# A change to a kernel

A Trainium2 kernel in raw Bass. Each change is traced through the code before it is run; then its result is given, and at the end why.

## The inputs

From the reference program:

~~~python
D_MODEL = 1024
BATCH = 1
SEQ = 1024
DEPTH = 1
CONV_WIDTH = D_MODEL
CONV_K = 3
N_Q_HEADS = 16
N_KV_HEADS = 4
HEAD_DIM = 64
ATTN_WIDTH = N_Q_HEADS * HEAD_DIM
KV_WIDTH = N_KV_HEADS * HEAD_DIM
WINDOW = 128
BLOCK = 128
N_BRANCHES = 2
EPS = 1e-6
NEG_INF = -1e30
IN_SIZES = (CONV_WIDTH, CONV_WIDTH, CONV_WIDTH, CONV_WIDTH,
            ATTN_WIDTH, KV_WIDTH, KV_WIDTH, ATTN_WIDTH,
            N_BRANCHES * D_MODEL)
IN_COLS = sum(IN_SIZES)
SPLIT_POINTS = tuple(int(c) for c in np.cumsum(IN_SIZES)[:-1])
N_MIXERS = 2
N_ATTN_LAYERS = (DEPTH + N_MIXERS - 1) // N_MIXERS
N_SSM_LAYERS = DEPTH // N_MIXERS
ATTN_HEAD_DIM = 64
ATTN_HEADS = D_MODEL // ATTN_HEAD_DIM
Q_BLOCK = 128
SSM_EXPAND = 2
SSM_D_INNER = SSM_EXPAND * D_MODEL
SSM_HEAD_DIM = 64
SSM_HEADS = SSM_D_INNER // SSM_HEAD_DIM
SSM_GROUPS = 8
SSM_STATE = 128
SSM_CONV = 4
SSM_CHUNK = 128
SSM_XBC = SSM_D_INNER + 2 * SSM_GROUPS * SSM_STATE
FFN_DIM = 2816
FFN_CONV = 3
PLE_DIM = 256
LN_EPS = 1e-5
def setup_inputs(seed=0):
    out = dict(first_inputs(seed))
    for name, value in second_inputs(seed + 1).items():
        if name != "x":
            out[name + "_2"] = value
    return out
def setup_inputs(seed=0):
    import zlib
    import numpy as np
    out = dict(_drawn_inputs(seed))
    spreads = {}
    factors = {'q_norm_g': 8.0,
     'k_norm_g': 8.0,
     'sinks': 200.0,
     'gate_b': 8.0,
     'ln_mix_b_2': 2.84,
     'ffn_conv_b_2': 8.0,
     'ln_ffn_b_2': 2.953,
     'ple_b_gate_2': 23.955}
    for name, (base, spread) in spreads.items():
        noise = np.random.default_rng([zlib.crc32(name.encode()), seed]).standard_normal(out[name].shape)
        drawn = base * np.exp(spread * noise) if base else spread * noise
        out[name] = __import__('jax').numpy.asarray(drawn.astype(out[name].dtype))
    for name, factor in factors.items():
        out[name] = (out[name] * factor).astype(out[name].dtype)
    return out
~~~

## The kernel

This version passes the check below. Parts that the changes do not touch are left out, as marked.

~~~python
from contextlib import ExitStack
import numpy as np
import concourse.bass as bass
import concourse.mybir as mybir
F32 = mybir.dt.float32
F32R = mybir.dt.float32r
ALU = mybir.AluOpType
ACT = mybir.ActivationFunctionType
AX = mybir.AxisListType.X
P = 128
D = 1024
S = 1024
KT = D // P
HALF = 512
# ... lines 15 to 18 left out
FT = FFN // P
NGRP = FT // 2
PLE_KT = 2
NEG = -1e30
SCALE = DH ** -0.5
ALPHA = 2.0 ** 0.25
# ... lines 25 to 28 left out
U_PAIR = U_SWA + 5
U_AOUT = U_PAIR + 3 * NPAIR - 1
U_OUT = U_AOUT + KT
# ... lines 32 to 42 stand in the diff
O_PLE = T_FFN + 4 * NGRP
O_GATE = O_PLE + KT
C_NORM = 0
C_CONV = C_NORM + KT
C_QG = C_CONV + 3 * KT
C_KG = C_QG + 1
C_GATEB = C_KG + 1
C_FCW = C_GATEB + 2 * KT
C_FCB = C_FCW + 3 * FT
C_LN1G = C_FCB + FT
C_LN1B = C_LN1G + KT
C_LN2G = C_LN1B + KT
C_LN2B = C_LN2G + KT
C_PLEB = C_LN2B + KT
C_BF = C_PLEB + KT
C_SINK = C_BF + 1
# ... lines 59 to 65 stand in the diff
        self.sq = sem(n + "_sq")
        self.sq_used = sem(n + "_sq_used")
        self.std = sem(n + "_std")
        self.rstd = sem(n + "_rstd")
        self.y = sem(n + "_y")
        self.yb = sem(n + "_yb")
        self.hi = sem(n + "_hi")
        self.lo = sem(n + "_lo")
# ... lines 74 to 94 left out
        self.hi = sem(n + "_hi")
        self.lo = sem(n + "_lo")
# ... lines 97 to 110 left out
def build(nc, xT, weights, cols, pT, out, t_scr, g_scr, c_scr):
    ctx = ExitStack()
    with ctx:
# ... lines 114 to 128 left out
        feat_mean = fixed("feat_mean", [P, P], F32)
        cst = fixed("cst", [P, N_COLS], F32)
        eps_rms = fixed("eps_rms", [P, 1], F32)
        eps_ln = fixed("eps_ln", [P, 1], F32)
# ... lines 133 to 139 left out
        a_hi = fixed("a_hi", [P, KT, S], F32R)
        a_lo_at = top[0]
        a_lo = fixed("a_lo", [P, KT, S], F32R)
        b_hi_at = top[0]
        b_hi = fixed("b_hi", [P, KT, S], F32R)
        b_lo_at = top[0]
        b_lo = fixed("b_lo", [P, KT, S], F32R)
        over_at = top[0]
        def overlay(at, *specs):
            top[0] = at
# ... lines 150 to 156 stand in the diff
        cv_v, cv_u, cv_y, cv_g, cv_o = overlay(over_at, ("cv_v", [P, S], F32), ("cv_u", [P, S + 2], F32),
                                               ("cv_y", [P, S], F32), ("cv_g", [P, S], F32), ("cv_o", [P, S], F32))
        mix_y, mix_g, mix_t = overlay(over_at, ("mix_y", [P, S], F32), ("mix_g", [P, S], F32), ("mix_t", [P, S], F32))
        def psum(name, n):
            return ctx.enter_context(nc.psum_tensor(name, [P, n], F32))
        bank = [psum(f"bank{h}", HALF) for h in range(2)]
        score = [psum(f"score{s}", S) for s in range(2)]
        flip = psum("flip", HALF)
        pv = psum("pv", HALF)
        down_bank = [[score[h][:, m * HALF:(m + 1) * HALF] for m in range(2)] for h in range(2)]
# ... lines 167 to 184 left out
        x_in0, x_in1, x_sum = overlay(over_at + 20 * 1024, ("x_in0", [P, S], F32), ("x_in1", [P, S], F32),
                                      ("x_sum", [P, S], F32))
        fq_hi0, fq_lo0, fk_hi0, fk_lo0, fq_hi1, fq_lo1, fk_hi1, fk_lo1 = overlay(
            a_lo_at, *((f"f{x}_{part}{t}", [P, S], F32R) for t in range(2) for x in ("q", "k") for part in ("hi", "lo")))
        f_hi, f_lo = ((fq_hi0, fk_hi0), (fq_hi1, fk_hi1)), ((fq_lo0, fk_lo0), (fq_lo1, fk_lo1))
        (f_o,) = overlay(a_hi_at, ("f_o", [P, KT, S], F32))
        fv, fp0, fp1, fp2, fp_hi, fp_lo, fc0, fc1, f_fold, f_raw = overlay(
            over_at, ("fv", [P, NB, 2, P], F32R), ("fp0", [P, S], F32), ("fp1", [P, S], F32),
# ... lines 193 to 200 stand in the diff
            ("g_sig", [P, S], F32), ("g_out", [P, S], F32))
        def sem(name):
            return ctx.enter_context(nc.semaphore(name))
        cols_in = sem("cols_in")
# ... lines 205 to 207 left out
        w_lo = sem("w_lo")
        tile_done = [sem(f"tile_done{h}") for h in range(2)]
        tile_out = [sem(f"tile_out{h}") for h in range(2)]
        n0, n1, n2 = NormSemaphores(sem, "n0"), NormSemaphores(sem, "n1"), NormSemaphores(sem, "n2")
        sw, fx = AttentionSemaphores(sem, "sw"), AttentionSemaphores(sem, "fx")
        conv_step = sem("conv_step")
        conv_o = sem("conv_o")
# ... lines 215 to 223 left out
        x_in = [sem(f"x_in_{s}") for s in range(2)]
# ... lines 225 to 229 left out
        z_part = sem("z_part")
        ffn_pad = sem("ffn_pad")
        up_conv = sem("up_conv")
        up_gelu = sem("up_gelu")
        up_prod = sem("up_prod")
        up_hi = sem("up_hi")
        up_lo = sem("up_lo")
        down_out = [sem(f"down_out{h}") for h in range(2)]
        z_alpha = sem("z_alpha")
        p_in = sem("p_in")
        ple_hi = sem("ple_hi")
        ple_lo = sem("ple_lo")
# ... lines 242 to 250 left out
        def hs(h):
            return slice(h * HALF, (h + 1) * HALF)
        def col(c):
            return cst[:, bass.ds(c, 1)] if not isinstance(c, int) else cst[:, c:c + 1]
        @block.sync
        def _(sp):
# ... lines 257 to 263 left out
        def _(pool):
# ... lines 265 to 279 left out
            pool.wait_ge(const_made, 10)
            nc.gpsimd.tensor_scalar(ident_r[:], ident[:], 1.0, 1.0, ALU.mult, ALU.mult).then_inc(const_made, 1)
            nc.gpsimd.tensor_scalar(mask_r[:], mask_f[:], 1.0, 1.0, ALU.mult, ALU.mult).then_inc(const_made, 1)
# ... lines 283 to 292 stand in the diff
                    src = raw[b][:].rearrange("p (k c) -> p k c", c=P)
# ... lines 294 to 338 stand in the diff
                    for h in range(2):
# ... lines 340 to 358 stand in the diff
            def flip_v(at, dst, src, h, ready):
                pe.wait_ge(tile_out[h], ready)
                for b in range(4):
                    last = nc.tensor.transpose(dst[:, b * P:(b + 1) * P],
                                               src[:, (4 * h + b) * P:(4 * h + b + 1) * P], ident[:])
                last.then_inc(at.v_flip, 1)
            def part(u, t, slot, h, k, hi, lo):
# ... lines 366 to 372 left out
                for j, (ws, a) in enumerate(((whi, hi), (whi, lo), (wlo, hi))):
                    last = nc.tensor.matmul(bank[0][:], ws[slot][:, k, :], a[:, k, hs(h)],
# ... lines 375 to 464 left out
            def forget_pair(it, pp, fills):
# ... lines 466 to 520 left out
                for s in range(NST):
# ... lines 522 to 525 left out
                        for i in range(8 * (s // 3) + (0, 3, 6)[s % 3], 8 * (s // 3) + (3, 6, 8)[s % 3]):
                            forget_part(it if pp == 0 else it + 1, 1 - pp, i)
# ... lines 528 to 536 stand in the diff
            with pe.Fori(0, KT) as j:
                for c, (hi, lo) in enumerate(((b_hi, b_lo), (a_hi, a_lo))):
                    tile(j * 2 + (U_MIX + c), j * 2 + (U_MIX + c), c, hi, lo)
            for c in range(5):
                u = U_SWA + c
                tile(u, u, u % 2, a_hi, a_lo)
# ... lines 543 to 566 left out
            tile(U_F, U_F, U_F % 2, b_hi, b_lo)
            for i in range(40):
                forget_part(0, 0, i)
            with pe.Fori(0, NPAIR // 2 - 1) as it:
                for pp in range(2):
                    forget_pair(it, pp, True)
            for pp in range(2):
# ... lines 574 to 584 stand in the diff
            def down(u, group, parity, seen):
# ... lines 586 to 632 stand in the diff
                    nc.scalar.activation(dst[:, hs(h)], bank[h][:], ACT.Copy).then_inc(tile_out[h], 1)
            def v_hi(at, v, src, h, n):
                act.wait_ge(at.v_flip, n + 1)
                nc.scalar.activation(v[:, 4 * h:4 * h + 4, :, 0:DH],
                                     src.rearrange("p (b h d) -> p b h d", h=2, d=DH), ACT.Copy).then_inc(at.v_hi, 1)
            def raw_and_square(src, t, n, h, raw, square):
                act.wait_ge(tile_done[h], t + 1)
                nc.scalar.activation(raw[:, hs(h)], src[:], ACT.Copy).then_inc(tile_out[h], 1)
                act.wait_ge(tile_out[h], t + 1)
# ... lines 642 to 653 left out
            def window_pair(it, pp):
# ... lines 655 to 659 left out
                def expo(s):
# ... lines 661 to 663 left out
                    for j in range(4):
                        cols = slice(j * 2 * P, (j + 1) * 2 * P)
                        one = slice(4 * (s % 2) + j, 4 * (s % 2) + j + 1)
                        nc.scalar.activation(sp[s % 2][:, cols], score[s % 2][:, cols], ACT.Exp, bias=neg_max[:, one],
                                             scale=SCALE, accum_out=row_sum[:, one]).then_inc(sw.exp, 1)
# ... lines 669 to 731 left out
            def forget_pair(it, pp, fills):
# ... lines 733 to 740 left out
                def normalise(s):
                    w = (STEPS[s][1] + 1) * P
                    act.wait_ge(fx.inv, st + (s + 1))
                    nc.scalar.activation(fp[s % 3][:, 0:w], fp[s % 3][:, 0:w], ACT.Copy,
                                         scale=row_inv[:, s % 4:s % 4 + 1]).then_inc(fx.prob, 1)
# ... lines 746 to 760 left out
                for s in range(NST):
# ... lines 762 to 769 left out
                    if s % 4 == 3:
                        act.wait_ge(fx.o, gr + s // 4)
                        act.wait_ge(fx.pv, it * 16 + (8 * pp + (s + 1) // 2))
                        nc.scalar.activation(f_fold[0:DH, :], pv[DH:P, :], ACT.Copy).then_inc(fx.fold, 1)
# ... lines 774 to 783 stand in the diff
                for h in range(2):
# ... lines 785 to 790 stand in the diff
                copy_tile(mix_y, j * 2 + U_MIX)
                for h in range(2):
                    act.wait_ge(tile_done[h], j * 2 + (U_MIX + 2))
                    settle()
                    nc.scalar.activation(mix_g[:, hs(h)], bank[h][:], ACT.Sigmoid,
                                         bias=col(j + C_GATEB)).then_inc(tile_out[h], 1)
# ... lines 797 to 863 left out
            for h in range(2):
                act.wait_ge(tile_done[h], U_F + 1)
                nc.scalar.activation(fp0[0:16, hs(h)], bank[h][0:16, :], ACT.Identity,
                                     bias=cst[0:16, C_BF:C_BF + 1]).then_inc(tile_out[h], 1)
# ... lines 868 to 881 left out
            with act.Fori(0, NPAIR // 2 - 1) as it:
                for pp in range(2):
                    forget_pair(it, pp, True)
            for pp in range(2):
                forget_pair(NPAIR // 2 - 1, pp, pp == 0)
# ... lines 887 to 910 stand in the diff
                    up(it * 24 + (T_FFN + 4 + 12 * g), it * 4 + (2 * g + 2), (g + 1) % 2)
            act.wait_ge(up_lo, 2 * FT)
            for k in range(PLE_KT):
                act.dma_start(p_raw[:, k, :], pT[k, :, :]).then_inc(p_in, 16)
# ... lines 915 to 923 stand in the diff
                        act.wait_ge(g_done, 2 * j - 1 + h)
                    act.wait_ge(tile_done[h], T_GATE + j + 1)
                    nc.scalar.activation(g_sig[:, hs(h)], bank[h][:], ACT.Sigmoid, bias=col(C_PLEB + j)).then_inc(tile_out[h], 1)
                act.wait_ge(g_sum, 2 * j + 2)
                act.dma_start(out[j, :, :], g_out[:]).then_inc(out_stored, 16)
            act.wait_ge(out_stored, 16 * KT)
        @block.vector
# ... lines 931 to 952 stand in the diff
                                dst[:, 4 * h:4 * h + 4, :, 0:DH].bitcast(F32), ALU.subtract).then_inc(at.v_lo, 1)
            def normed(n, gain, raw, square):
                dve.wait_ge(sw.q_rstd, n * 2 + 2)
                v.scalar_tensor_tensor(raw[:], raw[:], col(gain), square[:], ALU.mult, ALU.mult).then_inc(sw.q_n, 1)
            def normed_lo(n, hi, lo, raw):
                dve.wait_ge(sw.q_hi, n + 1)
                v.tensor_tensor(lo[:], raw[:], hi[:].bitcast(F32), ALU.subtract).then_inc(sw.q_lo, 1)
# ... lines 960 to 1023 left out
            def forget_pair(it, pp, fills):
                st, ch, gr = it * (2 * NST) + pp * NST, it * (2 * NCH) + pp * NCH, it * 8 + 4 * pp
                following = (it, 1) if pp == 0 else (it + 1, 0)
                def maxima(s):
# ... lines 1028 to 1035 left out
                    v.tensor_tensor_reduce(out=fp[s % 3][:, 0:w], in0=score[s % 2][:, 0:w], in1=fc[hh][:, 0:w],
                                           scale=SCALE, scalar=-3.0e38, op0=ALU.subtract, op1=ALU.max,
# ... lines 1038 to 1056 left out
                for s in range(NST):
# ... lines 1058 to 1065 left out
                    if s % 4 == 3:
                        hh, qb = STEPS[s]
                        dve.wait_ge(fx.fold, gr + (s // 4 + 1))
                        v.tensor_tensor(f_o[hh * DH:(hh + 1) * DH, it * 2 + pp, hs(qb // 4)], pv[0:DH, :],
# ... lines 1070 to 1077 stand in the diff
                    dve.wait_ge(tile_out[h], i * 4 + 1)
                    dve.wait_ge(tile_done[h], i * 4 + 2)
                    v.tensor_tensor(cv_u[:, 2 + h * HALF:2 + (h + 1) * HALF], bank[h][:], cv_v[:, hs(h)],
                                    ALU.mult).then_inc(tile_out[h], 1)
                for h in range(2):
                    dve.wait_ge(tile_out[h], i * 4 + 2)
                v.tensor_scalar(cv_y[:], cv_u[:, 0:S], col(i * 3 + C_CONV), None, ALU.mult).then_inc(conv_step, 1)
# ... lines 1085 to 1156 left out
            with dve.Fori(0, NPAIR // 2 - 1) as it:
# ... lines 1158 to 1160 left out
                forget_pair(NPAIR // 2 - 1, pp, pp == 0)
            for j in range(NPAIR):
                dve.wait_ge(fx.o_hi, j + 1)
# ... lines 1164 to 1183 stand in the diff
                    dve.wait_ge(tile_out[h], before + (2 * c + 2))
                v.tensor_scalar(up_y[:], up_g[:, 0:S], col(f * 3 + C_FCW), col(f + C_FCB), ALU.mult,
                                ALU.add).then_inc(up_conv, 1)
                for k in (1, 2):
                    dve.wait_ge(up_conv, f * 3 + k)
                    v.scalar_tensor_tensor(up_y[:], up_g[:, k:k + S], col(f * 3 + (C_FCW + k)), up_y[:], ALU.mult,
                                           ALU.add).then_inc(up_conv, 1)
            def gated(n, c, parity):
                f = n + c
                dve.wait_ge(up_gelu, f + 1)
                for h in range(2):
                    v.tensor_tensor(up_o[:, hs(h)], up_y[:, hs(h)], up_u[:, hs(h)], ALU.mult).then_inc(up_prod, 1)
                for h in range(2):
                    dve.wait_ge(up_hi, f * 2 + (h + 1))
                    v.tensor_tensor(a_lo[:, 2 * parity + c, hs(h)], up_o[:, hs(h)],
                                    a_hi[:, 2 * parity + c, hs(h)].bitcast(F32), ALU.subtract).then_inc(up_lo, 1)
            def down(t, m):
# ... lines 1201 to 1208 stand in the diff
            dve.wait_ge(z_alpha, KT)
            with dve.Fori(0, (NGRP - 1) // 2) as it:
                for g in range(2):
                    n = it * 4 + (2 * g + 2)
                    before = it * 8 + (T_FFN + 4 + 4 * g)
                    t = it * 24 + (T_FFN + 8 + 12 * g)
                    convolved(before, n, 0)
                    gated(n, 0, (g + 1) % 2)
                    convolved(before, n, 1)
                    for m in range(2):
                        down(t, m)
                    gated(n, 1, (g + 1) % 2)
# ... lines 1221 to 1239 stand in the diff
                for h in range(2):
                    dve.wait_ge(tile_out[h], O_GATE + j + 1)
                    v.tensor_tensor(g_out[:, hs(h)], ple[:, j, hs(h)], g_sig[:, hs(h)], ALU.mult).then_inc(g_done, 1)
                for h in range(2):
                    dve.wait_ge(g_done, 2 * j + h + 1)
                    v.tensor_tensor(g_out[:, hs(h)], g_out[:, hs(h)], z[:, j, hs(h)], ALU.add).then_inc(g_sum, 1)
def lay_out(a):
    a = {k: np.asarray(v) for k, v in a.items()}
    def units(w):
        n = w.shape[1] // P
        return w.reshape(KT, P, n, P).transpose(2, 1, 0, 3).reshape(n, P, KT * P)
# ... lines 1251 to 1261 left out
    seq = []
    for i in range(KT):
        seq += [v_c[i], c_c[i], b_c[i], z_c[i]]
    for i in range(KT):
        seq += [conv_out[i], g_a[i]]
    seq += [k[0], k[1], q[0], v[0], v[1]]
    for p in range(NPAIR):
        seq += ([q[p + 1]] if p + 1 < NPAIR else []) + [z_a[p], g_b[p]]
    seq += [*attn_out, *w_out]
    w2 = a["attn_w_in_2"][0]
    seq += [*units(np.pad(w2[:, 3 * D:], ((0, 0), (0, P - 2 * NPAIR))))]
# ... lines 1273 to 1279 stand in the diff
    for n in range(NGRP):
        seq += [u[2 * n], g[2 * n], u[2 * n + 1], g[2 * n + 1]]
        if n:
            seq += [*down[n - 1]]
    seq += [*down[-1], *quarters(a["ple_w_proj_2"][0]), *units(a["ple_w_gate_2"][0])]
    weights = np.stack(seq)
    assert weights.shape[0] == U_END
# ... lines 1287 to 1316 left out
~~~

## The check

Each version is built for the chip and then run in the instruction-level simulator with its race detector on. The run must end, and the outputs must be finite and agree with the reference within bounds. A version can fail by a data race, a semaphore race, a deadlock, NaN or inf, wrong values, a read of memory that it has not written, or a refusal by the build. The simulator fills memory that was never written with NaN and refuses most reads of bytes that still belong to an earlier tile.

## Change 1, to the kernel above

~~~diff
--- before.py
+++ after.py
@@ -32,11 +32,12 @@
 U_F = U_OUT + KT
 U_FOX = U_F + 1
 U_FOUT = U_FOX + 3 * NPAIR
-U_FFN = U_FOUT + KT
+U_FFN = U_FOUT + 2 * KT
 U_PLE = U_FFN + 6 * NGRP
 U_GATE = U_PLE + 2
 U_END = U_GATE + KT
-T_FFN = U_FFN
+T_FOUT = U_FOUT
+T_FFN = T_FOUT + KT
 T_PLE = T_FFN + 12 * NGRP
 T_GATE = T_PLE + KT
 T_END = T_GATE + KT
@@ -59,7 +60,7 @@
 N_COLS = C_SINK + 2 * NPAIR
 class NormSemaphores:
     def __init__(self, sem, n):
-        self.x_in = sem(n + "_x_in")
+        self.x_in = [sem(f"{n}_x_in{h}") for h in range(2)]
         self.acc = sem(n + "_acc")
         self.mean = sem(n + "_mean")
         self.centred = sem(n + "_centred")
@@ -150,7 +151,7 @@
             made = [fixed(*x) for x in specs]
             assert top[0] <= total, (top[0], total)
             return made
-        z, sq0, sq1, nrm, acc = overlay(over_at, ("z", [P, KT, S], F32), ("sq0", [P, S], F32), ("sq1", [P, S], F32),
+        z, sq0, sq1, nrm, acc = overlay(over_at, ("z", [P, KT, S], F32), ("sq0", [P, HALF], F32), ("sq1", [P, HALF], F32),
                                         ("nrm", [P, S], F32), ("acc", [P, S], F32))
         sq = [sq0, sq1]
         (mask_f,) = overlay(b_hi_at, ("mask_f", [P, 3 * P], F32))
@@ -193,8 +194,9 @@
             ("fp2", [P, S], F32), ("fp_hi", [P, NB, 2, P], F32R), ("fp_lo", [P, NB, 2, P], F32R), ("fc0", [P, S], F32), ("fc1", [P, S], F32),
             ("f_fold", [P, HALF], F32), ("f_raw", [P, S], F32))
         fp, fc = (fp0, fp1, fp2), (fc0, fc1)
-        _, up_u, up_g, up_y, up_o = overlay(over_at, ("z_again", [P, KT, S], F32), ("up_u", [P, S], F32),
-                                            ("up_g", [P, S + 2], F32), ("up_y", [P, S], F32), ("up_o", [P, S], F32))
+        *_, up_y, up_o, up_u, up_g = overlay(
+            over_at, ("z_again", [P, KT, S], F32), ("sq_again", [P, 2 * HALF], F32), ("up_y", [P, S], F32),
+            ("up_o", [P, S], F32), ("up_u", [P, S], F32), ("up_g", [P, S + 2], F32))
         (ple,) = overlay(b_hi_at, ("ple", [P, KT, S], F32))
         p_raw, p_hi, p_lo, g_sig, g_out = overlay(
             b_lo_at, ("p_raw", [P, PLE_KT, S], F32), ("p_hi", [P, PLE_KT, S], F32R), ("p_lo", [P, PLE_KT, S], F32R),
@@ -283,10 +285,10 @@
             nc.gpsimd.memset(eps_rms[:], RMS_EPS).then_inc(const_made, 1)
             nc.gpsimd.memset(eps_ln[:], LN_EPS).then_inc(const_made, 1)
             settle = settler(pool)
-            def split(u, slot, freed):
+            def split(u, slot, done, freed):
                 for b in range(2):
-                    if freed is not None and b == 0:
-                        pool.wait_ge(tile_done[1], freed)
+                    if done is not None and b == 0:
+                        pool.wait_ge(done, freed)
                     pool.wait_ge(raw_in[b], u * 16 + 16)
                     settle()
                     hi, lo = whi[slot][:, 4 * b:4 * b + 4, :], wlo[slot][:, 4 * b:4 * b + 4, :]
@@ -294,45 +296,46 @@
                     nc.gpsimd.tensor_scalar(hi, src, 1.0, 1.0, ALU.mult, ALU.mult).then_inc(w_hi, 1)
                     pool.wait_ge(w_hi, u * 2 + (b + 1))
                     nc.gpsimd.tensor_tensor(lo, src, hi.bitcast(F32), ALU.subtract).then_inc(w_lo, 1)
-            split(0, 0, None)
-            split(1, 1, None)
-            assert (U_FFN + 4 - 2) % 2 == 1
-            with pool.Fori(0, (U_FFN + 4 - 3) // 2) as it:
+            split(0, 0, None, 0)
+            split(1, 1, None, 0)
+            assert (U_FOUT + 2 - 2) % 2 == 1
+            with pool.Fori(0, (U_FOUT - 1) // 2) as it:
                 for c in range(2):
-                    split(it * 2 + (2 + c), c, it * 2 + (1 + c))
-            u = U_FFN + 3
-            split(u, u % 2, u - 1)
+                    split(it * 2 + (2 + c), c, tile_done[1], it * 2 + (1 + c))
+            u = U_FOUT + 1
+            split(u, u % 2, tile_done[1], u - 1)
+            with pool.Fori(0, KT) as it:
+                for c in range(2):
+                    u = U_FOUT + 2 + c
+                    split(it * 2 + u, u % 2, tile_done[c], it + (T_FOUT + 1))
+            for c in range(2):
+                u = U_FFN + 2 + c
+                split(u, u % 2, tile_done[1], T_FFN + 1 + c)
             freed = (-1, 0, 1, 2, 3, 4)
             with pool.Fori(0, NGRP - 1) as it:
                 for c in range(6):
-                    split(it * 6 + (U_FFN + 4 + c), (U_FFN + c) % 2, it * 12 + (T_FFN + 4 + freed[c]))
+                    split(it * 6 + (U_FFN + 4 + c), (U_FFN + c) % 2, tile_done[1], it * 12 + (T_FFN + 4 + freed[c]))
             t = T_FFN + 4 + 12 * (NGRP - 1)
             for c, freed in enumerate((t - 4, t, t + 4, t + 8)):
                 u = U_FFN + 4 + 6 * (NGRP - 1) + c
-                split(u, u % 2, freed)
+                split(u, u % 2, tile_done[1], freed)
             for c in range(KT):
                 u = U_GATE + c
-                split(u, u % 2, (T_PLE + 4, T_PLE + 8)[c] if c < 2 else T_GATE + c - 1)
+                split(u, u % 2, tile_done[1], (T_PLE + 4, T_PLE + 8)[c] if c < 2 else T_GATE + c - 1)
         @block.tensor
         def _(pe):
-            def product(psum_ap, w, hi, lo, kts, wk, h):
+            def product(psum_ap, w, hi, lo, kts, wk, h, first=True, final=True):
                 n = len(kts)
                 for i, (kt, k) in enumerate(zip(kts, wk)):
                     for j, (ws, a) in enumerate(((whi, hi), (whi, lo), (wlo, hi))):
                         last = nc.tensor.matmul(psum_ap, ws[w][:, k, :], a[:, kt, hs(h)],
-                                                start=(i == 0 and j == 0), stop=(i == n - 1 and j == 2))
+                                                start=(first and i == 0 and j == 0), stop=(final and i == n - 1 and j == 2))
                 return last
             def tile(u, before, slot, hi, lo):
                 pe.wait_ge(w_lo, u * 2 + 2)
                 for h in range(2):
                     pe.wait_ge(tile_out[h], before)
                     product(bank[h][:], slot, hi, lo, range(KT), range(KT), h).then_inc(tile_done[h], 1)
-            def quarter_tiles(u, before, slot, hi, lo, kts):
-                pe.wait_ge(w_lo, u * 2 + 2)
-                for m in range(4):
-                    for h in range(2):
-                        pe.wait_ge(tile_out[h], before + m)
-                        product(bank[h][:], slot, hi, lo, kts, (2 * m, 2 * m + 1), h).then_inc(tile_done[h], 1)
             def down_tiles(u, group, q, slot, kts):
                 pe.wait_ge(w_lo, u * 2 + 2)
                 for m in range(4 * q, 4 * q + 4):
@@ -340,19 +343,23 @@
                         pe.wait_ge(down_out[h], group * KT + max(m - 1, 0))
                         product(down_bank[h][m % 2], slot, a_hi, a_lo, kts, (2 * (m % 4), 2 * (m % 4) + 1),
                                 h).then_inc(tile_done[h], 1)
-            def norm(ns, mean):
-                if mean:
-                    for h in range(2):
-                        if h == 0:
-                            pe.wait_ge(ns.acc, 2 * KT)
-                        nc.tensor.matmul(score[0][:, hs(h)], feat_mean[:], acc[:, hs(h)],
-                                         start=True, stop=True).then_inc(ns.mean, 1)
-                for j in range(KT):
-                    pe.wait_ge(ns.sq, j + 1)
-                    for h in range(2):
-                        last = nc.tensor.matmul(score[1][:, hs(h)], feat_mean[:], sq[j % 2][:, hs(h)],
-                                                start=(j == 0), stop=(j == KT - 1))
-                    last.then_inc(ns.sq_used, 1)
+            def mean(ns, h):
+                pe.wait_ge(ns.acc, h * KT + KT)
+                nc.tensor.matmul(score[0][:, hs(h)], feat_mean[:], acc[:, hs(h)], start=True, stop=True).then_inc(ns.mean, 1)
+            def squares(ns, h, tiles):
+                for j in tiles:
+                    i = h * KT + j
+                    pe.wait_ge(ns.sq, i + 1)
+                    nc.tensor.matmul(score[1][:, hs(h)], feat_mean[:], sq[i % 2][:], start=(j == 0),
+                                     stop=(j == KT - 1)).then_inc(ns.sq_used, 1)
+            def half(u, before, slot, hi, lo, h, ready=None):
+                pe.wait_ge(w_lo, u * 2 + 2)
+                pe.wait_ge(tile_out[h], before)
+                for k in range(KT):
+                    if ready is not None:
+                        pe.wait_ge(ready, h * KT + k + 1)
+                    last = product(bank[h][:], slot, hi, lo, [k], [k], h, k == 0, k == KT - 1)
+                last.then_inc(tile_done[h], 1)
             def mean_square(n, h, dst, square):
                 pe.wait_ge(sw.q_sq, n * 2 + (h + 1))
                 nc.tensor.matmul(dst, head_mean[:], square[:, hs(h)], start=True, stop=True).then_inc(sw.q_ms, 1)
@@ -528,9 +535,14 @@
                     if s % 2:
                         values(s)
             pe.wait_ge(const_made, 14)
-            norm(n0, False)
-            pe.wait_ge(n0.lo, KT)
-            with pe.Fori(0, KT) as i:
+            for h in range(2):
+                squares(n0, h, range(KT))
+            for h in range(2):
+                for c in range(2):
+                    half(c, c, c, a_hi, a_lo, h, n0.lo)
+            for c in (2, 3):
+                tile(c, c, c % 2, a_hi, a_lo)
+            with pe.Fori(1, KT) as i:
                 for c in range(4):
                     tile(i * 4 + c, i * 4 + c, c % 2, a_hi, a_lo)
             pe.wait_ge(conv_lo, 2 * KT)
@@ -574,11 +586,20 @@
                 forget_pair(NPAIR // 2 - 1, pp, pp == 0)
             pe.wait_ge(tile_out[1], U_FOUT)
             pe.wait_ge(fx.o_lo, NPAIR)
-            with pe.Fori(0, KT // 2) as j:
+            def out_half(j, i, c, h):
+                pe.wait_ge(w_lo, (i + U_FOUT) * 2 + 2)
+                pe.wait_ge(tile_out[c], j + (T_FOUT + h * KT // 2))
+                product(bank[c][:], (U_FOUT + c) % 2, a_lo, a_hi, range(KT), range(KT), h).then_inc(tile_done[c], 1)
+            with pe.Fori(0, KT // 2) as it:
                 for c in range(2):
-                    tile(j * 2 + (U_FOUT + c), j * 2 + (U_FOUT + c), (U_FOUT + c) % 2, a_lo, a_hi)
-            norm(n1, True)
-            pe.wait_ge(n1.lo, KT)
+                    out_half(it, it * 2 + c, c, 0)
+            for j in range(KT):
+                out_half(j // 2, KT + j, j % 2, 1)
+                if j == 0:
+                    mean(n1, 0)
+                elif j <= 4:
+                    squares(n1, 0, (2 * j - 2, 2 * j - 1))
+            mean(n1, 1)
             def up(u, before):
                 for c in range(4):
                     tile(u + c, before + c, (U_FFN + c) % 2, b_hi, b_lo)
@@ -586,47 +607,80 @@
                 pe.wait_ge(up_lo, seen)
                 for q in range(2):
                     down_tiles(u + q, group, q, (U_FFN + q) % 2, (2 * parity, 2 * parity + 1))
-            up(U_FFN, T_FFN)
+            half(U_FFN, T_FFN, U_FFN % 2, b_hi, b_lo, 0, n1.lo)
+            squares(n1, 1, range(KT))
+            half(U_FFN + 1, T_FFN + 1, (U_FFN + 1) % 2, b_hi, b_lo, 0, n1.lo)
+            for c in range(2):
+                half(U_FFN + c, T_FFN + c, (U_FFN + c) % 2, b_hi, b_lo, 1, n1.lo)
+            for c in (2, 3):
+                tile(U_FFN + c, T_FFN + c, (U_FFN + c) % 2, b_hi, b_lo)
             with pe.Fori(0, (NGRP - 1) // 2) as it:
                 for g in range(2):
                     u = U_FFN + 4 + 6 * g
                     up(it * 12 + u, it * 8 + (T_FFN + 4 + 4 * g))
                     down(it * 12 + (u + 4), it * 2 + g, g, it * 8 + 4 * (g + 1))
-            down(U_PLE - 2, NGRP - 1, (NGRP - 1) % 2, 4 * NGRP)
+            pe.wait_ge(up_lo, 4 * NGRP)
+            pe.wait_ge(w_lo, U_PLE * 2)
+            kts = (2 * ((NGRP - 1) % 2), 2 * ((NGRP - 1) % 2) + 1)
+            for h in range(2):
+                for m in range(KT):
+                    pe.wait_ge(down_out[h], (NGRP - 1) * KT + max(m - 1, 0))
+                    product(down_bank[h][m % 2], (U_PLE - 2 + m // 4) % 2, a_hi, a_lo, kts, (2 * (m % 4), 2 * (m % 4) + 1),
+                            h).then_inc(tile_done[h], 1)
+                    if h == 1 and m == 1:
+                        mean(n2, 0)
             pe.wait_ge(ple_lo, PLE_KT)
-            for q in range(2):
-                quarter_tiles(U_PLE + q, O_PLE + 4 * q, (U_PLE + q) % 2, p_hi, p_lo, range(PLE_KT))
-            norm(n2, True)
-            pe.wait_ge(n2.lo, KT)
-            for j in range(KT):
+            def ple_tile(m):
+                u = U_PLE + m // 4
+                if m % 4 == 0:
+                    pe.wait_ge(w_lo, u * 2 + 2)
+                for h in range(2):
+                    pe.wait_ge(tile_out[h], O_PLE + m)
+                    product(bank[h][:], u % 2, p_hi, p_lo, range(PLE_KT), (2 * (m % 4), 2 * (m % 4) + 1),
+                            h).then_inc(tile_done[h], 1)
+            ple_tile(0)
+            mean(n2, 1)
+            ple_tile(1)
+            pe.wait_ge(down_out[1], NGRP * KT)
+            squares(n2, 0, range(KT))
+            ple_tile(2)
+            ple_tile(3)
+            squares(n2, 1, range(KT))
+            for m in range(4, KT):
+                ple_tile(m)
+            for h in range(2):
+                half(U_GATE, O_GATE, U_GATE % 2, a_hi, a_lo, h, n2.lo)
+            for j in range(1, KT):
                 tile(U_GATE + j, O_GATE + j, (U_GATE + j) % 2, a_hi, a_lo)
         @block.scalar
         def _(act):
             settle = settler(act)
             act.dma_start(cst[:], cols).then_inc(cols_in, 16)
-            for j in range(KT):
-                act.dma_start(z[:, j, :], xT[j, :, :]).then_inc(n0.x_in, 16)
-            def norm(ns, mean, hi, bias):
+            for h in range(2):
                 for j in range(KT):
-                    if mean:
-                        act.wait_ge(ns.centred, j + 1)
-                    elif j == 0:
-                        act.wait_ge(ns.x_in, 16 * KT)
-                    if j >= 2:
-                        act.wait_ge(ns.sq_used, j - 1)
-                    nc.scalar.activation(sq[j % 2][:], z[:, j, :], ACT.Square).then_inc(ns.sq, 1)
-                act.wait_ge(ns.sq_used, KT)
-                act.wait_ge(cols_in, 16)
+                    act.dma_start(z[:, j, hs(h)], xT[j, :, hs(h)]).then_inc(n0.x_in[h], 16)
+            def square(ns, h, j, mean):
+                i = h * KT + j
+                if mean:
+                    act.wait_ge(ns.centred, i + 1)
+                else:
+                    act.wait_ge(ns.x_in[h], 16 * KT)
+                if i >= 2:
+                    act.wait_ge(ns.sq_used, i - 1)
+                nc.scalar.activation(sq[i % 2][:], z[:, j, hs(h)], ACT.Square).then_inc(ns.sq, 1)
+            def root(ns, h, eps):
+                act.wait_ge(ns.sq_used, (h + 1) * KT)
                 act.wait_ge(const_made, 14)
-                nc.scalar.activation(nrm[:], score[1][:], ACT.Ln, bias=eps_ln[:] if mean else eps_rms[:]).then_inc(ns.std, 1)
-                act.wait_ge(ns.std, 1)
-                nc.scalar.activation(nrm[:], nrm[:], ACT.Exp, scale=-0.5).then_inc(ns.rstd, 1)
-                for j in range(KT):
-                    act.wait_ge(ns.y, j + 1)
-                    if bias is not None:
-                        nc.scalar.activation(z[:, j, :], z[:, j, :], ACT.Identity, bias=col(bias + j)).then_inc(ns.yb, 1)
-                        act.wait_ge(ns.yb, j + 1)
-                    nc.scalar.activation(hi[:, j, :], z[:, j, :], ACT.Copy).then_inc(ns.hi, 1)
+                nc.scalar.activation(nrm[:, hs(h)], score[1][:, hs(h)], ACT.Ln, bias=eps[:]).then_inc(ns.std, 1)
+                act.wait_ge(ns.std, h + 1)
+                nc.scalar.activation(nrm[:, hs(h)], nrm[:, hs(h)], ACT.Exp, scale=-0.5).then_inc(ns.rstd, 1)
+            def norm_hi(ns, h, j, hi, bias):
+                i = h * KT + j
+                act.wait_ge(ns.y, i + 1)
+                if bias is not None:
+                    nc.scalar.activation(z[:, j, hs(h)], z[:, j, hs(h)], ACT.Identity, bias=col(bias + j)).then_inc(ns.yb, 1)
+                    act.wait_ge(ns.yb, i + 1)
+                nc.scalar.activation(hi[:, j, hs(h)], z[:, j, hs(h)], ACT.Copy).then_inc(ns.hi, 1)
             def copy_tile(dst, t):
                 for h in range(2):
                     act.wait_ge(tile_done[h], t + 1)
@@ -774,10 +828,23 @@
                     if fills and s in (9, 15):
                         act.wait_ge(fx.max, st + (8 if s == 9 else 16))
                         sums_in(*following, s // 15)
-            norm(n0, False, a_hi, None)
-            with act.Fori(0, KT) as i:
-                act.wait_ge(conv_o, i * 2)
-                copy_tile(cv_v, i * 4)
+            for j in range(KT):
+                square(n0, 0, j, False)
+            root(n0, 0, eps_rms)
+            act.wait_ge(cols_in, 16)
+            for j in range(KT):
+                square(n0, 1, j, False)
+                norm_hi(n0, 0, j, a_hi, None)
+            root(n0, 1, eps_rms)
+            def copy_half(dst, t, h):
+                act.wait_ge(tile_done[h], t + 1)
+                nc.scalar.activation(dst[:, hs(h)], bank[h][:], ACT.Copy).then_inc(tile_out[h], 1)
+            act.wait_ge(n0.y, KT + 1)
+            copy_half(cv_v, 0, 0)
+            for j in range(KT):
+                norm_hi(n0, 1, j, a_hi, None)
+            copy_half(cv_v, 0, 1)
+            def conv_tile(i):
                 for h in range(2):
                     act.wait_ge(tile_done[h], i * 4 + 4)
                     nc.scalar.activation(cv_g[:, hs(h)], bank[h][:], ACT.Silu).then_inc(tile_out[h], 1)
@@ -785,6 +852,11 @@
                     act.wait_ge(conv_o, i * 2 + (h + 1))
                     settle()
                     nc.scalar.activation(b_hi[:, i, hs(h)], cv_o[:, hs(h)], ACT.Copy).then_inc(conv_hi, 1)
+            conv_tile(0)
+            with act.Fori(1, KT) as i:
+                act.wait_ge(conv_o, i * 2)
+                copy_tile(cv_v, i * 4)
+                conv_tile(i)
             act.wait_ge(conv_lo, 2 * KT)
             with act.Fori(0, KT) as j:
                 act.wait_ge(mix_done, j * 2)
@@ -887,24 +959,38 @@
             act.wait_ge(fx.o, 4 * NPAIR)
             for j in range(NPAIR):
                 nc.scalar.activation(a_lo[:, j, :], f_o[:, j, :], ACT.Copy).then_inc(fx.o_hi, 1)
-            norm(n1, True, b_hi, C_LN1B)
-            act.wait_ge(n1.lo, KT)
+            def gate_half(t, c, h):
+                act.wait_ge(tile_done[h], t + (2 * c + 2))
+                nc.scalar.activation(up_g[:, 2 + h * HALF:2 + (h + 1) * HALF], bank[h][:], ACT.Copy).then_inc(tile_out[h], 1)
+            for h in range(2):
+                for j in range(KT):
+                    square(n1, h, j, True)
+                if h == 1:
+                    act.wait_ge(n1.lo, KT)
+                    copy_half(up_u, T_FFN, 0)
+                root(n1, h, eps_ln)
+                if h == 1:
+                    act.wait_ge(ffn_pad, 1)
+                    gate_half(T_FFN, 0, 0)
+                for j in range(KT):
+                    norm_hi(n1, h, j, b_hi, C_LN1B)
+            copy_half(up_u, T_FFN, 1)
+            gate_half(T_FFN, 0, 1)
             for j in range(KT):
+                act.wait_ge(n1.lo, KT + j + 1)
                 nc.scalar.activation(z[:, j, :], z[:, j, :], ACT.Copy, scale=ALPHA).then_inc(z_alpha, 1)
             def up(t, n, parity):
                 for c in range(2):
-                    act.wait_ge(up_prod, (n + c) * 2)
-                    copy_tile(up_u, t + 2 * c)
-                    for h in range(2):
-                        act.wait_ge(tile_done[h], t + (2 * c + 2))
-                        nc.scalar.activation(up_g[:, 2 + h * HALF:2 + (h + 1) * HALF], bank[h][:],
-                                             ACT.Copy).then_inc(tile_out[h], 1)
+                    if not isinstance(n, int) or c:
+                        act.wait_ge(up_prod, (n + c) * 2)
+                        copy_tile(up_u, t + 2 * c)
+                        for h in range(2):
+                            gate_half(t, c, h)
                     act.wait_ge(up_conv, (n + c) * 3 + 3)
                     nc.scalar.activation(up_y[:], up_y[:], ACT.Gelu).then_inc(up_gelu, 1)
                     for h in range(2):
                         act.wait_ge(up_prod, (n + c) * 2 + (h + 1))
                         nc.scalar.activation(a_hi[:, 2 * parity + c, hs(h)], up_o[:, hs(h)], ACT.Copy).then_inc(up_hi, 1)
-            act.wait_ge(ffn_pad, 1)
             up(T_FFN, 0, 0)
             with act.Fori(0, (NGRP - 1) // 2) as it:
                 for g in range(2):
@@ -915,9 +1001,22 @@
             act.wait_ge(p_in, 16 * PLE_KT)
             for k in range(PLE_KT):
                 nc.scalar.activation(p_hi[:, k, :], p_raw[:, k, :], ACT.Copy).then_inc(ple_hi, 1)
-            for m in range(KT):
+            for j in range(KT):
+                square(n2, 0, j, True)
+            for m in range(2):
                 copy_tile(ple[:, m, :], T_PLE + m)
-            norm(n2, True, a_hi, C_LN2B)
+            for j in range(KT):
+                square(n2, 1, j, True)
+            root(n2, 0, eps_ln)
+            for m in range(2, 4):
+                copy_tile(ple[:, m, :], T_PLE + m)
+            for j in range(KT):
+                norm_hi(n2, 0, j, a_hi, C_LN2B)
+            root(n2, 1, eps_ln)
+            for m in range(4, KT):
+                copy_tile(ple[:, m, :], T_PLE + m)
+                for j in (2 * m - 8, 2 * m - 7):
+                    norm_hi(n2, 1, j, a_hi, C_LN2B)
             for j in range(KT):
                 for h in range(2):
                     if j:
@@ -931,22 +1030,24 @@
         def _(dve):
             v = nc.vector
             settle = settler(dve)
-            def norm(ns, mean, hi, lo, gain):
-                if mean:
-                    dve.wait_ge(ns.mean, 2)
-                    for j in range(KT):
-                        v.tensor_tensor(z[:, j, :], z[:, j, :], score[0][:], ALU.subtract).then_inc(ns.centred, 1)
-                dve.wait_ge(ns.rstd, 1)
-                def scaled(j):
-                    if mean:
-                        dve.wait_ge(ns.sq, j + 1)
-                    v.scalar_tensor_tensor(z[:, j, :], z[:, j, :], col(gain + j), nrm[:], ALU.mult, ALU.mult).then_inc(ns.y, 1)
-                scaled(0)
-                for j in range(KT):
+            def centre(ns, h, j):
+                dve.wait_ge(ns.mean, h + 1)
+                v.tensor_tensor(z[:, j, hs(h)], z[:, j, hs(h)], score[0][:, hs(h)], ALU.subtract).then_inc(ns.centred, 1)
+            def scaled(ns, h, j, gain):
+                dve.wait_ge(ns.rstd, h + 1)
+                dve.wait_ge(ns.sq, h * KT + j + 1)
+                v.scalar_tensor_tensor(z[:, j, hs(h)], z[:, j, hs(h)], col(gain + j), nrm[:, hs(h)], ALU.mult,
+                                       ALU.mult).then_inc(ns.y, 1)
+            def norm_lo(ns, h, j, hi, lo):
+                dve.wait_ge(ns.hi, h * KT + j + 1)
+                v.tensor_tensor(lo[:, j, hs(h)], z[:, j, hs(h)], hi[:, j, hs(h)].bitcast(F32), ALU.subtract).then_inc(ns.lo, 1)
+            def scaled_and_lo(ns, h, hi, lo, gain, tiles):
+                for j in tiles:
+                    if j == 0:
+                        scaled(ns, h, 0, gain)
                     if j + 1 < KT:
-                        scaled(j + 1)
-                    dve.wait_ge(ns.hi, j + 1)
-                    v.tensor_tensor(lo[:, j, :], z[:, j, :], hi[:, j, :].bitcast(F32), ALU.subtract).then_inc(ns.lo, 1)
+                        scaled(ns, h, j + 1, gain)
+                    norm_lo(ns, h, j, hi, lo)
             def v_lo(at, dst, src, h, n):
                 dve.wait_ge(at.v_hi, n + 1)
                 v.tensor_tensor(dst[:, 4 * h:4 * h + 4, :, DH:P], src.rearrange("p (b h d) -> p b h d", h=2, d=DH),
@@ -1070,8 +1171,9 @@
                                         f_fold[0:DH, :], ALU.add).then_inc(fx.o, 1)
             dve.wait_ge(cols_in, 16)
             v.tensor_scalar(neg_sink[:], cst[:, C_SINK:C_SINK + 2 * NPAIR], -1.0, None, ALU.mult).then_inc(conv_step, 1)
-            norm(n0, False, a_hi, a_lo, C_NORM)
-            dve.wait_ge(n0.lo, KT)
+            for h in range(2):
+                scaled_and_lo(n0, h, a_hi, a_lo, C_NORM, range(KT))
+            dve.wait_ge(n0.lo, 2 * KT)
             v.memset(cv_u[:, 0:2], 0.0).then_inc(conv_step, 1)
             with dve.Fori(0, KT) as i:
                 for h in range(2):
@@ -1164,20 +1266,31 @@
                 v.tensor_tensor(a_hi[:, j, :], f_o[:, j, :], a_lo[:, j, :].bitcast(F32), ALU.subtract).then_inc(fx.o_lo, 1)
             dve.wait_ge(fx.o_lo, NPAIR)
             v.memset(acc[:], 0.0).then_inc(z_part, 1)
-            with dve.Fori(0, KT) as j:
-                for h in range(2):
-                    dve.wait_ge(tile_done[h], j + (U_FOUT + 1))
-                    v.scalar_tensor_tensor(z[:, j, hs(h)], b_hi[:, j, hs(h)].bitcast(F32), ALPHA, bank[h][:], ALU.mult,
-                                           ALU.add).then_inc(tile_out[h], 1)
-                for h in range(2):
-                    dve.wait_ge(tile_out[h], j + (U_FOUT + 1))
-                    v.scalar_tensor_tensor(z[:, j, hs(h)], b_lo[:, j, hs(h)].bitcast(F32), ALPHA, z[:, j, hs(h)], ALU.mult,
-                                           ALU.add).then_inc(z_part, 1)
-                for h in range(2):
-                    dve.wait_ge(z_part, j * 2 + (h + 2))
-                    v.tensor_tensor(acc[:, hs(h)], acc[:, hs(h)], z[:, j, hs(h)], ALU.add).then_inc(n1.acc, 1)
-                dve.wait_ge(n1.acc, j * 2 + 2)
-            norm(n1, True, b_hi, b_lo, C_LN1G)
+            v.memset(up_g[:, 0:2], 0.0).then_inc(ffn_pad, 1)
+            def out_half(j, i, c, h, summed):
+                done = T_FOUT + h * KT // 2 + 1
+                dve.wait_ge(tile_done[c], i + done)
+                v.scalar_tensor_tensor(z[:, j, hs(h)], b_hi[:, j, hs(h)].bitcast(F32), ALPHA, bank[c][:], ALU.mult,
+                                       ALU.add).then_inc(tile_out[c], 1)
+                dve.wait_ge(tile_out[c], i + done)
+                v.scalar_tensor_tensor(z[:, j, hs(h)], b_lo[:, j, hs(h)].bitcast(F32), ALPHA, z[:, j, hs(h)], ALU.mult,
+                                       ALU.add).then_inc(z_part, 1)
+                dve.wait_ge(z_part, summed + 2)
+                dve.wait_ge(n1.acc, summed)
+                v.tensor_tensor(acc[:, hs(h)], acc[:, hs(h)], z[:, j, hs(h)], ALU.add).then_inc(n1.acc, 1)
+            with dve.Fori(0, KT // 2) as it:
+                for c in range(2):
+                    out_half(it * 2 + c, it, c, 0, it * 2 + c)
+            for j in range(KT):
+                out_half(j, j // 2, j % 2, 1, KT + j)
+                if j < 4:
+                    for k in (2 * j, 2 * j + 1):
+                        centre(n1, 0, k)
+                else:
+                    scaled_and_lo(n1, 0, b_hi, b_lo, C_LN1G, (2 * j - 8, 2 * j - 7))
+            for j in range(KT):
+                centre(n1, 1, j)
+            scaled_and_lo(n1, 1, b_hi, b_lo, C_LN1G, range(KT))
             def convolved(before, n, c):
                 f = n + c
                 for h in range(2):
@@ -1201,8 +1314,6 @@
                 for h in range(2):
                     dve.wait_ge(tile_done[h], t + (m + 1))
                     v.tensor_tensor(z[:, m, hs(h)], z[:, m, hs(h)], down_bank[h][m % 2], ALU.add).then_inc(down_out[h], 1)
-            dve.wait_ge(n1.lo, KT)
-            v.memset(up_g[:, 0:2], 0.0).then_inc(ffn_pad, 1)
             for c in range(2):
                 convolved(T_FFN, 0, c)
                 gated(0, c, 0)
@@ -1221,19 +1332,26 @@
                     for m in range(2, KT):
                         down(t, m)
             dve.wait_ge(up_lo, 2 * FT)
-            for m in range(KT):
-                down(T_PLE - KT, m)
-                for h in range(2):
+            for h in range(2):
+                for m in range(KT):
+                    dve.wait_ge(tile_done[h], T_PLE - KT + m + 1)
+                    v.tensor_tensor(z[:, m, hs(h)], z[:, m, hs(h)], down_bank[h][m % 2], ALU.add).then_inc(down_out[h], 1)
                     dve.wait_ge(down_out[h], (NGRP - 1) * KT + m + 1)
                     if m:
-                        dve.wait_ge(n2.acc, 2 * m)
+                        dve.wait_ge(n2.acc, h * KT + m)
                         v.tensor_tensor(acc[:, hs(h)], acc[:, hs(h)], z[:, m, hs(h)], ALU.add).then_inc(n2.acc, 1)
                     else:
                         v.tensor_copy(acc[:, hs(h)], z[:, m, hs(h)]).then_inc(n2.acc, 1)
-            for k in range(PLE_KT):
-                dve.wait_ge(ple_hi, k + 1)
-                v.tensor_tensor(p_lo[:, k, :], p_raw[:, k, :], p_hi[:, k, :].bitcast(F32), ALU.subtract).then_inc(ple_lo, 1)
-            norm(n2, True, a_hi, a_lo, C_LN2G)
+                if h == 0:
+                    for k in range(PLE_KT):
+                        dve.wait_ge(ple_hi, k + 1)
+                        v.tensor_tensor(p_lo[:, k, :], p_raw[:, k, :], p_hi[:, k, :].bitcast(F32),
+                                        ALU.subtract).then_inc(ple_lo, 1)
+            for h in range(2):
+                for j in range(KT):
+                    centre(n2, h, j)
+            for h in range(2):
+                scaled_and_lo(n2, h, a_hi, a_lo, C_LN2G, range(KT))
             for j in range(KT):
                 if j:
                     dve.wait_ge(out_stored, 16 * j)
@@ -1273,7 +1391,7 @@
     fq, fk, fv = (units(w2[:, i * D:(i + 1) * D]) for i in range(3))
     for p in range(NPAIR):
         seq += [fq[p], fk[p], fv[p]]
-    seq += [*units(a["attn_w_out_2"][0])]
+    seq += [*units(a["attn_w_out_2"][0])] * 2
     w_up, w_down = a["ffn_w_up_2"][0], a["ffn_w_down_2"][0]
     u, g = units(w_up[:, :FFN]), units(w_up[:, FFN:])
     down = [quarters(w_down[n * 2 * P:(n + 1) * 2 * P]) for n in range(NGRP)]
~~~

### Trace

1. The diff, in order.
- Constants: `U_FFN` moves to `U_FOUT + 2 * KT`. `T_FOUT` is new, and `T_FFN = T_FOUT + KT`.
- `x_in` becomes two semaphores. `sq0` and `sq1` shrink to `HALF` columns.
- Overlay: `up_y` and `up_o` now lie on `nrm` and `acc`; `up_u` and `up_g` lie past them.
- Pool: `split` takes the semaphore to wait on, and new loops cover the 16 out-projection units.
- PE: `norm` becomes `mean`, `squares` and `half`; `quarter_tiles` becomes `ple_tile`. The start, out-projection, last down, PLE and gate sequences are reordered.
- Act: `square`, `root`, `norm_hi`, `copy_half` and `gate_half` run by halves. PLE copies are interleaved with the third norm.
- DVE: `centre`, `scaled` and `norm_lo` run by halves, with new `out_half` and last-down loops.
- `lay_out`: the output weights appear twice.

2. Pool and weight slots. The assert makes `U_FOUT` odd, so the first loop covers units 2 to `U_FOUT`, and `U_FOUT + 1` follows. In the next loop, trip 0 loads `U_FOUT+2` after `tile_done[0] >= T_FOUT+1`, which is unit `U_FOUT` finishing on bank 0. Trip 7 loads `U_FFN` and `U_FFN+1` after `T_FFN`. `U_FFN+2` waits for `tile_done[1] >= T_FFN+1`, the second half of `U_FFN`, with its first half earlier on the PE. The 16 stacked units match the new `U_FFN`. The slots agree.

3. Overlay bytes relative to `over_at`: z 0-32 KiB, sq 32-36, nrm/up_y 36-40, acc/up_o 40-44, up_u 44-48, up_g 48-52 plus 8 bytes. Does the early fill of `up_u` and `up_g` strike live norm data? No: both lie beyond `acc`. The early memset of `up_g[:, 0:2]` falls on `f_raw` (46-50 KiB), after `fx.o_lo >= NPAIR`. The total cannot be formed, since `total` and several fixed buffers are left out.

4. First norm. `square` at i=2 waits for `sq_used >= 1`, and the PE runs all 16 squares before anything that needs act's later copies. `half(0, ..., h=0)` gets `n0.lo` 1 to 8, act then does `copy_half(cv_v, 0, 0)`, so `half(1, ..., h=0)` sees `tile_out[0] >= 1`. `cv_v` shares bytes with `z[:, 0]`; is z still read? `tile_done[0] >= 1` implies `n0.lo >= 8` for the first half, and `tile_done[1] >= 1` implies 16 for the second. Both reads are finished.

5. Out-projection and second norm. DVE `out_half` at j=0, h=0 has `z_part` at 2 when `summed + 2 = 2`; the last has `summed = 15` and needs 17, which is the memset plus 16. On the PE, j=1 issues its tile and then needs `sq` 1 and 2, fed by the centring DVE does at j=0. At j=4 the PE issues squares 6 and 7, and DVE's `scaled_and_lo` in that trip gets `rstd` after `sq_used >= 8`. `b_hi` is overwritten only in the half whose reads DVE has finished. Means and squares of different halves use different 2 KiB banks.

6. First FFN group. The PE does `half(U_FFN, h=0)`, then `squares(n1, 1)`, then `half(U_FFN+1, h=0)`. Act does 8 squares for h=1, then `copy_half(up_u, T_FFN, 0)`, then `root`. Do act's squares block? Square i=10 needs `sq_used >= 9`, and the PE reaches those squares once `half(U_FFN, h=0)` is issued, which needs `tile_out[0] >= T_FFN` (DVE) and `n1.lo` up to 8 (act's earlier `norm_hi`). No act copy stands between. The order is live.

7. Last down. PE waits `w_lo >= U_PLE*2`, so both units are resident. The passes run h=0, m 0-7, then h=1; `tile_done[1] >= t+4` therefore also implies the h=0 uses of that unit. `mean(n2, 0)` writes `score[0][:, 0:512]`, the same bank as `down_bank[0][0]`; `n2.acc >= 8` comes after DVE's reads of it. DVE's h=0 pass needs only PE's h=0 tiles, so the PE can stop there safely.

8. PLE and third norm on the PE, in program order:
`ple_tile(0)`
`mean(n2, 1)`
`ple_tile(1)`
`pe.wait_ge(down_out[1], NGRP * KT)`
`squares(n2, 0, range(KT))`.
`ple_tile(m)` has `pe.wait_ge(tile_out[h], O_PLE + m)`. Each up group adds four to each `tile_out[h]` (two copies, two gates), so after `NGRP` groups the value is `T_FFN + 4 * NGRP = O_PLE`. Thus `ple_tile(0)` runs, and `ple_tile(1)` needs one further increment of `tile_out[0]`. The only next producer is act's `copy_tile(ple[:, 0, :], T_PLE)`.

9. Act in the same stretch:
`for j in range(KT): square(n2, 0, j, True)`
`for m in range(2): copy_tile(ple[:, m, :], T_PLE + m)`.
All eight squares precede the first copy. `square` with h=0 has i=j and `if i >= 2: act.wait_ge(ns.sq_used, i - 1)`. Squares 0 and 1 pass once `centred` reaches 1 and 2. Square 2 waits for `n2.sq_used >= 1`.

10. Who raises `n2.sq_used`? Only `squares`, at its matmul's `.then_inc(ns.sq_used, 1)`, and the first call for n2 comes after `ple_tile(1)`. The PE stands at `tile_out[0] >= O_PLE + 1`, so that matmul is not issued. The Trainium skill (architecture page) says each engine has its own instruction stream and program counter, meeting others only through semaphores; the TensorE page allows only LDWEIGHTS to be pulled ahead, with matmuls in program order. The square matmul cannot pass the tile that stands before it.

11. Could DVE release either side? After its last-down pass DVE does `centre(n2, h, j)` for both halves: `mean` reaches 2, since `mean(n2, 1)` precedes `ple_tile(1)`. It then waits for `n2.rstd >= 1` from act's `root`, which lies behind the blocked square. DVE increments no `tile_out` here. Pool's gate splits wait for `T_PLE + 4`. No other engine breaks the ring.

12. Remaining places. The gate units would follow `T_PLE+4`, `T_PLE+8` and `T_GATE+c-1`, consistent with `half(U_GATE, ...)`, but are not reached.

13. Forecast: the earlier reorderings close. In the third norm, PE needs act's copy of PLE tile 0 before its squares, while act needs PE's first square matmul before its third square and its copy. This ring forms on every schedule, so the run should stop without ending; the unseen space total is a lesser doubt.

Verdict before the run: it deadlocks (chance of passing: 3 in 100).

### Result

The version deadlocked.

~~~text
DeadlockException: Deadlock detected!
simulate(): machine quiescent with 30 timeline(s) still parked — deadlock:
  core 0 I-12644: parked on SemWait { wait: SyncWait { sync_type: semaphore, id: 144, ant_name: Some("n2_rstd"), wait_mode: sem_ge_imm, wait_value: Some(1), wait_reg: None }, receive_overhead_ns: 11 }
  core 0 I-12811: parked on SemWait { wait: SyncWait { sync_type: semaphore, id: 105, ant_name: Some("w_lo"), wait_mode: sem_ge_reg, wait_value: None, wait_reg: Some("SP_tmp_160") }, receive_overhead_ns: 0 }
  core 0 I-575: parked on SemWait { wait: SyncWait { sync_type: semaphore, id: 107, ant_name: Some("tile_done1"), wait_mode: sem_ge_imm, wait_value: Some(261), wait_reg: None }, receive_overhead_ns: 8 }
  core 0 I-6976: parked on SemWait { wait: SyncWait { sync_type: semaphore, id: 108, ant_name: Some("tile_out0"), wait_mode: sem_ge_imm, wait_value: Some(170), wait_reg: None }, receive_overhead_ns: 29 }
  core 0 I-9783: parked on SemWait { wait: 
~~~

## Trying a fix

Steps 8 to 11 hold: `n2_rstd` 1 is DVE's wait; `tile_out0` 170, `O_PLE + 1`, is the PE's in `ple_tile(1)`; `tile_done1` 261, `T_PLE + 4`, is Pool's. The cut entry is likely act's. Each square group must precede the tile needing act's later copy, `ple_tile(3)` included.

~~~diff
--- before.py
+++ after.py
@@ -641,10 +641,10 @@
             ple_tile(0)
             mean(n2, 1)
-            ple_tile(1)
             pe.wait_ge(down_out[1], NGRP * KT)
             squares(n2, 0, range(KT))
+            ple_tile(1)
             ple_tile(2)
+            squares(n2, 1, range(KT))
             ple_tile(3)
-            squares(n2, 1, range(KT))
             for m in range(4, KT):
                 ple_tile(m)
~~~

Act's first eight squares are consumed before `ple_tile(1)` needs copy 0. Copies 0 and 1 then release tiles 1 and 2; the second eight squares are consumed before `ple_tile(3)` needs copy 2, which would have been the next ring. All counts stay, and `down_out[1]` still guards `score[1]`. The bytes do not change. The main doubt is a race or value fault in the third norm or the gate stage, which no run has reached. Chance of passing: 87 in 100.

The patched version passed the check.

The run confirms that the check passes with both square groups moved; the patched version was not run on a chip. The patch cures both rings, and neither move was tested alone. It gives up issuing `ple_tile(1)` and `ple_tile(3)` ahead of the squares. "Each square group must precede the tile" is too strong: by the same trace, moving act's `copy_tile` calls ahead of the waiting squares would also serve.

## Why change 1 failed

The rule comes from the code and the Trainium skill's architecture page: engines run separate streams and meet only at semaphores. Before the change both queues had one order, all PLE tiles and their copies, then the norm. The skill's page on debugging hangs lists unsatisfiable semaphore waits as a cause, so a chip would hang too (not run).

The trace in hindsight. The forecast was right, and steps 8 to 11 decided it; they hold. The trace did not follow the second ring, between the h = 1 squares and the copy of PLE tile 2; the failing run stops before it, and the patched version has neither ring. The space total, left open in steps 3 and 13 because its lines are left out, is settled: the build went through.

To carry over. When matmuls that another engine waits for are interleaved with tiles whose banks that engine must empty, write both queues side by side and check that each copy stands before the first wait on a matmul issued after the tile needing it. Where a double-buffered producer is involved, count how many items it can issue before that wait.
